# A change to a kernel

A Trainium2 kernel in Tile. Each change is traced through the code before it is run; then its result is given, and at the end why.

## The inputs

From the reference program:

~~~python
D_MODEL = 1024
BATCH = 1
SEQ = 256
DEPTH = 1
HEAD_DIM = 64
N_HEADS_DSA = (D_MODEL // 2) // HEAD_DIM
N_HEADS_MOBA = (D_MODEL // 2) // HEAD_DIM
W_DSA = N_HEADS_DSA * HEAD_DIM
W_MOBA = N_HEADS_MOBA * HEAD_DIM
N_IDX_HEADS = 4
IDX_DIM = 64
DSA_TOPK = 256
MOBA_BLOCK = 256
MOBA_TOPK = 3
D_FF = ((8 * D_MODEL // 3 + 255) // 256) * 256
D_PLE = 256
ROPE_THETA = 10000.0
EPS = 1e-6
DSA_Q_BLOCK = 128
MOBA_Q_BLOCK = 16
IN_SPLITS = (W_DSA, HEAD_DIM, HEAD_DIM, N_IDX_HEADS * IDX_DIM, IDX_DIM, N_IDX_HEADS,
             W_MOBA, W_MOBA, W_MOBA)
N_IN = sum(IN_SPLITS)
kernel_name = "hymba_dsa_moba_hybrid_layer"
_drawn_inputs = setup_inputs
def setup_inputs(seed: int = 0) -> dict:
    key = jax.random.key(seed)
    ks = jax.random.split(key, 16)
    f32 = jnp.float32
    nrm = lambda k, shape, fan_in: jax.random.normal(k, shape, f32) * (fan_in ** -0.5)
    gain = lambda k, n: 1.0 + 0.02 * jax.random.normal(k, (DEPTH, n), f32)
    return {
        "x": jax.random.normal(ks[0], (BATCH, SEQ, D_MODEL), f32),
        "p": jax.random.normal(ks[1], (DEPTH, BATCH, SEQ, D_PLE), f32),
        "g_attn": gain(ks[2], D_MODEL),
        "w_in": nrm(ks[3], (DEPTH, D_MODEL, N_IN), D_MODEL),
        "g_idx_k": gain(ks[4], IDX_DIM),
        "w_out": nrm(ks[5], (DEPTH, W_DSA + W_MOBA, D_MODEL), W_DSA + W_MOBA),
        "g_ffn": gain(ks[6], D_MODEL),
        "w_gate": nrm(ks[7], (DEPTH, D_MODEL, D_FF), D_MODEL),
        "w_up": nrm(ks[8], (DEPTH, D_MODEL, D_FF), D_MODEL),
        "w_down": nrm(ks[9], (DEPTH, D_FF, D_MODEL), D_FF),
        "g_ple": gain(ks[10], D_MODEL),
        "w_ple_gate": nrm(ks[11], (DEPTH, D_MODEL, D_MODEL), D_MODEL),
        "w_ple_proj": nrm(ks[12], (DEPTH, D_PLE, D_MODEL), D_PLE),
        "g_final": 1.0 + 0.02 * jax.random.normal(ks[13], (D_MODEL,), f32),
    }
def setup_inputs(seed=0):
    import zlib
    import numpy as np
    out = dict(_drawn_inputs(seed))
    spreads = {}
    factors = {'g_attn': 2.886, 'g_idx_k': 4.099, 'g_ffn': 4.084, 'g_ple': 8.0, 'g_final': 2.734}
    for name, (base, spread) in spreads.items():
        noise = np.random.default_rng([zlib.crc32(name.encode()), seed]).standard_normal(out[name].shape)
        drawn = base * np.exp(spread * noise) if base else spread * noise
        out[name] = __import__('jax').numpy.asarray(drawn.astype(out[name].dtype))
    for name, factor in factors.items():
        out[name] = (out[name] * factor).astype(out[name].dtype)
    return out
~~~

## The kernel

This version passes the check below.

~~~python
from contextlib import ExitStack
import concourse.bass as bass
import concourse.tile as tile
from concourse import mybir
from concourse.masks import make_identity
from concourse._compat import with_exitstack
F32 = mybir.dt.float32
F32R = mybir.dt.float32r
BF16 = mybir.dt.bfloat16
I32 = mybir.dt.int32
AF = mybir.ActivationFunctionType
ALU = mybir.AluOpType
AX = mybir.AxisListType
P = 128
D = 1024
KD = D // P
NT = 2
DFF = 2816
KF = DFF // P
NQ = 512
EPS = 1e-6
BIG = 1e30
NEG = -3.0e38
SENT = -3.3e38
TOPK = 64
LOOK = 3
WARM = 36
PF = {"g2": 0.375, "g3": 0.375, "g4": 0.25}
NS = 2
W0 = 452
AW = 1 + 256 + W0
URG = 100
IN_GROUPS = [(512, 964), (964, 1476), (1476, 1988), (1988, 2500), (0, 512)]
FF_BLOCKS = [(b * NQ, min(NQ, DFF - b * NQ)) for b in range((DFF + NQ - 1) // NQ)]
def _chunks():
    out = []
    order = [(1, k, 1) for k in range(NS)] + [(1, k, 2) for k in range(NS, KD, 2)]
    order += [(g, k, 4) for g in range(2, 5) for k in (0, 4)]
    out += [(f"g{g}", k, nk, IN_GROUPS[g][1] - IN_GROUPS[g][0], "w_in", IN_GROUPS[g][0]) for g, k, nk in order]
    out.append(("pp", 0, 2, D, "w_ple_proj", 0))
    out += [("wo", k0, 2, D, "w_out", 0) for k0 in (4, 6, 0, 2)]
    for b, (f0, fw) in enumerate(FF_BLOCKS):
        out += [(f"f{b}_{j}", k0, 4, fw, w, f0) for j, w in enumerate(("w_gate", "w_up")) for k0 in (0, 4)]
    out += [("wd", k0, 2, D, "w_down", 0) for k0 in range(0, KF, 2)]
    out += [(f"pg{c}", k0, 4, NQ, "w_ple_gate", c * NQ) for c in range(2) for k0 in (0, 4)]
    return out
CHUNKS = _chunks()
@with_exitstack
def layer_kernel(
    ctx: ExitStack,
    tc: tile.TileContext,
    xa: bass.AP,
    x: bass.AP,
    pT: bass.AP,
    w: bass.AP,
    g_k: bass.AP,
    g_ffn: bass.AP,
    g_ple: bass.AP,
    g_fin: bass.AP,
    cs: bass.AP,
    out: bass.AP,
):
    nc = tc.nc
    ctx.enter_context(tc.manual_schedule(engines={mybir.EngineType.PE}))
    cst = ctx.enter_context(tc.tile_pool(name="cst", bufs=1))
    wp = ctx.enter_context(tc.tile_pool(name="wp", bufs=3))
    act = ctx.enter_context(tc.tile_pool(name="act", bufs=1))
    sm = ctx.enter_context(tc.tile_pool(name="sm", bufs=2))
    ps_acc = ctx.enter_context(tc.tile_pool(name="ps_acc", bufs=4, space=bass.MemoryType.PSUM))
    ps_aux = ctx.enter_context(tc.tile_pool(name="ps_aux", bufs=4, space=bass.MemoryType.PSUM))
    def acc(name):
        return ps_acc.tile([P, NQ], F32, tag="acc", name=name)
    def aux(name):
        return ps_aux.tile([P, NQ], F32, tag="aux", name=name)
    chunks, off = [], 0
    for kind, k0, nk, width, _, _ in CHUNKS:
        n = P * nk * width
        chunks.append((kind, k0, w[off : off + n].rearrange("(p n) -> p n", p=P), nk, width))
        off += n
    index = {(c[0], c[1]): i for i, c in enumerate(chunks)}
    ready = {}
    state = {"hi": 0, "lo": 0}
    tiles = {}
    def load(upto):
        while state["hi"] <= min(upto, len(chunks) - 1):
            i = state["hi"]
            kind, k0, src, nk, cw = chunks[i]
            n = nk * cw
            if nk == 1:
                raw = a2.tile([P, n], F32, tag="pr", name=f"raw{i}", bufs=4)
            else:
                raw = wp.tile([P, 2048], F32, tag="raw", name=f"raw{i}")
            nc.sync.dma_start(raw[:, :n], src)
            if i == len(chunks) - 1:
                hi = state["ff"].tile([P, 2048], F32R, tag="hidH", name=f"hi{i}", bufs=1)
            elif nk == 1:
                hi = a2.tile([P, n], F32R, tag="rt2", name=f"hi{i}")
            else:
                hi = wp.tile([P, 2048], F32R, tag="hi", name=f"hi{i}")
            step = cw * max(1, min(nk, 1024 // cw))
            for o in range(0, n, step):
                nc.scalar.copy(hi[:, o : o + step], raw[:, o : o + step])
            tiles[i] = (raw, hi)
            state["hi"] += 1
    def split(upto):
        load(upto)
        while state["lo"] <= min(upto, len(chunks) - 1):
            i = state["lo"]
            kind, k0, src, nk, cw = chunks[i]
            n = nk * cw
            raw, hi = tiles.pop(i)
            if i == len(chunks) - 1:
                lo = state["ff"].tile([P, 2048], F32R, tag="hidL", name=f"lo{i}", bufs=1)
            elif nk == 1:
                lo = a2.tile([P, n], F32R, tag="r0", name=f"lo{i}")
            else:
                lo = wp.tile([P, 2048], F32R, tag="lo", name=f"lo{i}")
            step = cw * max(1, min(nk, 1024 // cw))
            np_ = int(PF.get(kind, 0) * n) // P * P
            if np_:
                nc.gpsimd.tensor_tensor(
                    lo[:, n - np_ : n], raw[:, n - np_ : n], hi[:, n - np_ : n].bitcast(F32), op=ALU.subtract
                )
            cuts = list(range(0, n - np_, step)) + [n - np_]
            for o, e in zip(cuts, cuts[1:]):
                nc.vector.tensor_tensor(
                    lo[:, o:e], raw[:, o:e], hi[:, o:e].bitcast(F32), op=ALU.subtract
                )
            ready[i] = (
                hi[:, :n].rearrange("p (k w) -> p k w", k=nk),
                lo[:, :n].rearrange("p (k w) -> p k w", k=nk),
            )
            state["lo"] += 1
    def need(kind, k0):
        i = index[(kind, k0)]
        load(i + LOOK)
        split(i)
        return ready[i]
    def mm3(ps, aH, aL, wH, wL, start, stop):
        nc.tensor.matmul(ps, aH, wH, start=start, stop=False)
        nc.tensor.matmul(ps, aH, wL, start=False, stop=False)
        nc.tensor.matmul(ps, aL, wH, start=False, stop=stop)
    def urgent():
        return tc.high_priority(offset=URG)
    def tsl(t):
        return slice(t * P, (t + 1) * P)
    def rsqrt(m, n, name):
        y = sm.tile([P, n], F32, tag=f"rs_y{n}", name=f"{name}_y", bufs=6)
        i = sm.tile([P, n], I32, tag=f"rs_i{n}", name=f"{name}_i")
        a = sm.tile([P, n], F32, tag=f"rs_a{n}", name=f"{name}_a")
        h = sm.tile([P, n], F32, tag=f"rs_h{n}", name=f"{name}_h")
        nc.vector.tensor_scalar(i, m.bitcast(I32), 1, None, op0=ALU.arith_shift_right)
        nc.vector.tensor_scalar(y.bitcast(I32), i, -1.0, float(0x5F3759DF), op0=ALU.mult, op1=ALU.add)
        nc.vector.tensor_scalar(h, m, -0.5, None, op0=ALU.mult)
        for _ in range(3):
            if n == 1:
                nc.vector.scalar_tensor_tensor(a, y, h, y, op0=ALU.mult, op1=ALU.mult)
            else:
                nc.vector.tensor_tensor(a, y, y, op=ALU.mult)
                nc.vector.tensor_tensor(a, a, h, op=ALU.mult)
            nc.vector.scalar_tensor_tensor(y, a, 1.5, y, op0=ALU.add, op1=ALU.mult)
        return y
    actx = ExitStack()
    at = actx.enter_context(tc.tile_pool(name="at", bufs=1))
    a2 = actx.enter_context(tc.tile_pool(name="a2", bufs=2))
    wz = wp.tile([P, P], BF16, tag="pTr", name="wz", bufs=1)
    nc.vector.memset(wz, 0.0)
    wps = aux("warm")
    for i in range(WARM):
        nc.tensor.matmul(wps[:, :P], wz, wz, start=i == 0, stop=i == WARM - 1)
    XH = act.tile([P, KD, 256], F32R, tag="XH", name="XH")
    XL = act.tile([P, KD, 256], F32R, tag="XL", name="XL")
    g0 = {}
    pair = {}
    def load_a(k):
        if k < NS:
            raw = a2.tile([P, AW], F32, tag="pT", name=f"a{k}", bufs=2)
            hi = a2.tile([P, W0], F32R, tag="lg", name=f"ahi{k}")
            lo = a2.tile([P, W0], F32R, tag="rel", name=f"alo{k}")
        else:
            if k % 2 == 0:
                pair["raw"] = wp.tile([P, 2048], F32, tag="raw", name=f"a{k}")
                pair["hi"] = wp.tile([P, 2048], F32R, tag="hi", name=f"ahi{k}")
                pair["lo"] = wp.tile([P, 2048], F32R, tag="lo", name=f"alo{k}")
            j = k % 2
            raw = pair["raw"][:, j * AW : (j + 1) * AW]
            hi = pair["hi"][:, j * W0 : (j + 1) * W0]
            lo = pair["lo"][:, j * W0 : (j + 1) * W0]
        nc.sync.dma_start(raw, xa[k * P * AW : (k + 1) * P * AW].rearrange("(p n) -> p n", p=P))
        gain, xk, wk = raw[:, 0:1], raw[:, 1:257], raw[:, 257:AW]
        nc.scalar.activation(XH[:, k, :], xk, AF.Copy, scale=gain)
        if k == 0:
            nc.vector.tensor_copy(hi, wk)
        else:
            nc.scalar.copy(hi, wk)
        nc.vector.scalar_tensor_tensor(
            XL[:, k, :], xk, gain, XH[:, k, :].bitcast(F32), op0=ALU.mult, op1=ALU.subtract
        )
        nc.vector.tensor_tensor(lo, wk, hi.bitcast(F32), op=ALU.subtract)
        g0[k] = (hi, lo)
    for k in range(KD):
        load_a(k)
        if k < NS:
            split(k)
    split(NS)
    h = act.tile([P, NT, D], F32, tag="h", name="h")
    nc.sync.dma_start(h, x)
    split(NS + 1)
    mm = sm.tile([P, 2 * NT], F32, tag="mm", name="mm")
    m_x = mm[:, 0:NT]
    ssx = sm.tile([P, NT], F32, tag="ssx", name="ssx")
    for t in range(NT):
        junk = wp.tile([P, D], BF16, tag="pTr", name=f"junk{t}", bufs=1)
        nc.scalar.activation(junk, h[:, t, :], AF.Square, accum_out=ssx[:, t : t + 1])
    split(NS + 2)
    load(NS + 3)
    cst_cs = cst.tile([P, NT, P], F32, tag="cs", name="cst_cs")
    nc.sync.dma_start(cst_cs, cs)
    gk = cst.tile([P, 64], F32, tag="gk", name="gk")
    nc.sync.dma_start(gk, g_k.partition_broadcast(P))
    ident = cst.tile([P, P], F32, tag="ident", name="ident")
    make_identity(nc, ident)
    ones = cst.tile([P, 1], F32, tag="ones", name="ones")
    nc.gpsimd.memset(ones, 1.0)
    with actx:
        cadd = at.tile([P, 256], F32, tag="cadd", name="cadd")
        init = at.tile([P, 256], F32, tag="init", name="init")
        for tl, fill in ((cadd, BIG), (init, NEG)):
            nc.gpsimd.memset(tl, 0.0)
            nc.gpsimd.affine_select(
                out=tl[:, P:256], in_=tl[:, P:256], pattern=[[-1, P]], compare_op=ALU.is_ge,
                fill=fill, base=0, channel_multiplier=1,
            )
        kcs = at.tile([P, NT, P], F32, tag="kcs", name="kcs")
        qcs = at.tile([P, NT, P], F32, tag="qcs", name="qcs")
        yH = act.tile([P, KD, 256], F32R, tag="yH", name="yH")
        yL = act.tile([P, KD, 256], F32R, tag="yL", name="yL")
        idxT = at.tile([P, 4, 256], F32, tag="idxT", name="idxT")
        qbT = at.tile([P, 4, 256], F32, tag="qbT", name="qbT")
        kbT = at.tile([P, 4, 256], F32, tag="kbT", name="kbT")
        qaT = at.tile([P, 4, 256], F32, tag="qaT", name="qaT")
        va = at.tile([P, NT, 64], F32, tag="va", name="va")
        vb = at.tile([P, NT, NQ], F32, tag="vb", name="vb")
        w4 = at.tile([P, NT, 4], F32, tag="w4", name="w4")
        dmask = at.tile([P, NT, 256], F32, tag="dmask", name="dmask")
        plan = {}
        def tick(*key):
            for f in plan.pop(key, ()):
                f()
        def piece(g, pss, k, ts):
            if g == 0:
                (wH, wL), r = g0[k], slice(None)
            else:
                c0 = max(c[1] for c in chunks if c[0] == f"g{g}" and c[1] <= k)
                wH, wL = need(f"g{g}", c0)
                wH, wL = wH[:, k - c0, :], wL[:, k - c0, :]
            width = wH.shape[1]
            for n, (aT, wT) in enumerate(((XH, wH), (XL, wH), (XH, wL)) if len(ts) > 1 else ((XH, wH), (XH, wL), (XL, wH))):
                for t in ts:
                    nc.tensor.matmul(
                        pss[t][:, :width], aT[:, k, tsl(t)], wT,
                        start=k == 0 and n == 0, stop=k == KD - 1 and n == 2,
                    )
        def group(g, pss, first=0):
            for i in range(first, KD):
                for k in (i - i % 2, i - i % 2 + 1):
                    piece(g, pss, k, (i % 2,))
                tick(f"g{g}", i)
        def rope(dst, src, tab, nh, name):
            t2 = a2.tile([P, 8, 64], F32, tag="rt2", name=f"{name}_t2")
            nc.vector.tensor_tensor(dst, src, tab[:, 0:64].unsqueeze(1).to_broadcast([P, nh, 64]), op=ALU.mult)
            nc.vector.tensor_tensor(
                t2[:, :nh, 0:32], src[:, :, 32:64], tab[:, 64:96].unsqueeze(1).to_broadcast([P, nh, 32]), op=ALU.mult
            )
            nc.vector.tensor_tensor(
                t2[:, :nh, 32:64], src[:, :, 0:32], tab[:, 96:128].unsqueeze(1).to_broadcast([P, nh, 32]), op=ALU.mult
            )
            nc.vector.tensor_tensor(dst, dst, t2[:, :nh, :], op=ALU.add)
        r0s = {}
        rxk = {}
        def rx_stats():
            nc.vector.tensor_scalar(m_x, ssx, 1.0 / D, EPS, op0=ALU.mult, op1=ALU.add)
            rx = rxk["rx"] = rsqrt(m_x, NT, "rx")
            for t in range(NT):
                nc.gpsimd.tensor_scalar(kcs[:, t, :], cst_cs[:, t, :], rx[:, t : t + 1], None, op0=ALU.mult)
                nc.gpsimd.tensor_scalar(
                    qcs[:, t, :], cst_cs[:, t, :], rx[:, t : t + 1], -0.125, op0=ALU.mult, op1=ALU.mult
                )
        def evac_g0(pss):
            mv = sm.tile([P, NT, 2], F32, tag="mv", name="mv", bufs=1)
            for t in range(NT):
                st = sm.tile([P, 6], F32, tag="st", name=f"st{t}")
                nc.vector.bn_stats(st, pss[t][:, 384:448])
                nc.vector.bn_aggr(mv[:, t, :], st)
            nc.vector.scalar_tensor_tensor(mm[:, NT : 2 * NT], m_x, EPS, mv[:, :, 1], op0=ALU.mult, op1=ALU.add)
            rx, sk = rxk["rx"], rsqrt(mm[:, NT : 2 * NT], NT, "sk")
            for t in range(NT):
                nc.scalar.activation(va[:, t, :], pss[t][:, 64:128], AF.Copy, scale=rx[:, t : t + 1])
                nc.vector.tensor_scalar(
                    w4[:, t, :], pss[t][:, 448:452], rx[:, t : t + 1], 0.0625, op0=ALU.mult, op1=ALU.mult
                )
            for t in range(NT):
                r0 = a2.tile([P, 8, 64], F32, tag="r0", name=f"r0_{t}")
                kn = sm.tile([P, 64], F32, tag="kn", name=f"kn{t}")
                kr = sm.tile([P, 64], F32, tag="kr", name=f"kr{t}")
                nc.vector.tensor_scalar(
                    kn, pss[t][:, 384:448], mv[:, t, 0:1], sk[:, t : t + 1], op0=ALU.subtract, op1=ALU.mult
                )
                nc.vector.tensor_tensor(kn, kn, gk, op=ALU.mult)
                rope(kr.unsqueeze(1), kn.unsqueeze(1), cst_cs[:, t, :], 1, f"ki{t}")
                nc.vector.tensor_copy(r0[:, 6:8, :], kr.unsqueeze(1).to_broadcast([P, 2, 64]))
                rope(r0[:, 0:6, :], pss[t][:, 0:384].rearrange("p (h d) -> p h d", d=64), kcs[:, t, :], 6, f"r0{t}")
                nc.vector.tensor_copy(r0[:, 1, :], r0[:, 0, :])
                r0s[t] = r0
        def transpose4(src, dstT, t, name):
            pt = aux(name)
            for b in range(4):
                nc.tensor.transpose(pt[:, b * P : (b + 1) * P], src[:, b * P : (b + 1) * P], ident)
            with urgent():
                nc.scalar.copy(dstT[:, :, tsl(t)], pt.rearrange("p (b n) -> p b n", b=4))
        def tp_idx(t):
            transpose4(r0s[t].rearrange("p h d -> p (h d)"), idxT, t, f"tidx{t}")
        ropes = {}
        def evac_rope(g, pss, tabs, name):
            for t in range(NT):
                r = a2.tile([P, 8, 64], F32, tag="r0", name=f"{name}{t}")
                rope(r, pss[t].rearrange("p (h d) -> p h d", d=64), tabs[:, t, :], 8, f"{name}{t}")
                ropes[(g, t)] = r
        def tp_rope(g, t, dstT):
            transpose4(ropes[(g, t)].rearrange("p h d -> p (h d)"), dstT, t, f"tr{g}{t}")
        scores = {}
        def qk_idx(t):
            n = (t + 1) * P
            s = scores[t] = a2.tile([P, 256], F32, tag="score", name=f"score{t}")
            off = 256 - n
            rels = []
            for e in range(2):
                ps = aux(f"qki{t}_{e}")
                r = slice(64 * e, 64 * e + 64)
                for i in range(2):
                    nc.tensor.matmul(
                        ps[:, i * n : (i + 1) * n], idxT[r, 1 + i, tsl(t)], idxT[r, 3, 0:n], start=True, stop=True
                    )
                rel = a2.tile([P, NQ], F32, tag="rel", name=f"rel{t}_{e}")
                nc.scalar.activation(rel[:, : 2 * n], ps[:, : 2 * n], AF.Relu)
                rels.append(rel)
            for hd in range(4):
                i = hd // 2
                prev = init[:, off:256] if hd == 0 else s[:, :n]
                nc.vector.scalar_tensor_tensor(
                    s[:, :n], rels[hd % 2][:, i * n : (i + 1) * n], w4[:, t, hd : hd + 1], prev, op0=ALU.mult, op1=ALU.add
                )
        def topk(t):
            n = (t + 1) * P
            off = 256 - n
            s = scores[t]
            m8 = sm.tile([P, 8], F32, tag="m8", name=f"m8_{t}")
            for _ in range(TOPK // 8):
                nc.vector.max(m8, s[:, :n])
                nc.vector.match_replace(s[:, :n], m8, s[:, :n], SENT)
            nc.vector.tensor_scalar(dmask[:, t, :n], s[:, :n], -3.2e38, BIG, op0=ALU.is_gt, op1=ALU.mult)
            nc.vector.tensor_tensor(dmask[:, t, :n], dmask[:, t, :n], cadd[:, off:256], op=ALU.max)
        class Unit:
            def __init__(self, kind, t, h0):
                self.kind, self.t, self.h0 = kind, t, h0
                self.n = (t + 1) * P
                self.nb = NQ // self.n
                self.name = f"{kind}{t}{h0}"
            def qk(self):
                t, n, nb = self.t, self.n, self.nb
                nh = 2 * nb
                pss = [aux(f"qk_{self.name}{e}") for e in range(2)]
                for i in range(nb):
                    for e in range(2):
                        r = slice(64 * e, 64 * e + 64)
                        pair = self.h0 // 2 + i
                        if self.kind == "a":
                            q, k = qaT[r, pair, tsl(t)], idxT[r, 0, 0:n]
                        else:
                            q, k = qbT[r, pair, tsl(t)], kbT[r, pair, 0:n]
                        nc.tensor.matmul(pss[e][:, i * n : (i + 1) * n], q, k, start=True, stop=True)
                mask = dmask[:, t, :n] if self.kind == "a" else cadd[:, 256 - n : 256]
                self.pr = []
                mn = sm.tile([P, 8], F32, tag="mn", name=f"mn_{self.name}", bufs=3)
                su = sm.tile([P, 8], F32, tag="su", name=f"su_{self.name}", bufs=3)
                rc = sm.tile([P, 8], F32, tag="rc", name=f"rc_{self.name}", bufs=3)
                for e in range(2):
                    ps = pss[e]
                    lg = a2.tile([P, NQ], F32, tag="lg", name=f"lg_{self.name}{e}")
                    pr = a2.tile([P, NQ], F32, tag="pr", name=f"pr_{self.name}{e}", bufs=4)
                    for i in range(nb):
                        sl = slice(i * n, (i + 1) * n)
                        j = e * nb + i
                        nc.vector.tensor_tensor_reduce(
                            lg[:, sl], ps[:, sl], mask, 1.0, 3.0e38, ALU.add, ALU.min, mn[:, j : j + 1]
                        )
                    for i in range(nb):
                        sl = slice(i * n, (i + 1) * n)
                        j = e * nb + i
                        nc.scalar.activation(
                            pr[:, sl], lg[:, sl], AF.Exp, bias=mn[:, j : j + 1], scale=-1.0, accum_out=su[:, j : j + 1]
                        )
                    je = slice(e * nb, (e + 1) * nb)
                    nc.vector.reciprocal(rc[:, je], su[:, je])
                    for i in range(nb):
                        sl = slice(i * n, (i + 1) * n)
                        j = e * nb + i
                        nc.vector.tensor_scalar(pr[:, sl], pr[:, sl], rc[:, j : j + 1], None, op0=ALU.mult)
                    self.pr.append(pr)
                self.pT = a2.tile([P, 2, NQ], F32, tag="pT", name=f"pT_{self.name}", bufs=2)
            def tp(self, e):
                pt = aux(f"pt_{self.name}{e}")
                for b in range(4):
                    nc.tensor.transpose(pt[:, b * P : (b + 1) * P], self.pr[e][:, b * P : (b + 1) * P], ident)
                with urgent():
                    nc.scalar.copy(self.pT[:, e, :], pt)
            def pv(self):
                t, nb = self.t, self.nb
                ns = t + 1
                pv = aux(f"pv_{self.name}")
                for i in range(nb):
                    for s in range(ns):
                        for e in range(2):
                            hd = self.h0 + 2 * i + e
                            v = va[:, s, :] if self.kind == "a" else vb[:, s, hd * 64 : (hd + 1) * 64]
                            b = i * ns + s
                            nc.tensor.matmul(
                                pv[64 * e : 64 * e + 64, i * P : (i + 1) * P],
                                v, self.pT[:, e, b * P : (b + 1) * P], start=s == 0, stop=s == ns - 1,
                            )
                k0 = (0 if self.kind == "a" else 4) + self.h0 // 2
                src = pv[:, : nb * P].rearrange("p (k n) -> p k n", k=nb)
                with urgent():
                    nc.scalar.copy(yH[:, k0 : k0 + nb, tsl(t)], src)
                    nc.vector.tensor_tensor(
                        yL[:, k0 : k0 + nb, tsl(t)], src, yH[:, k0 : k0 + nb, tsl(t)].bitcast(F32), op=ALU.subtract
                    )
        B = [Unit("b", t, h0) for t, h0 in ((0, 0), (1, 0), (1, 4))]
        A = [Unit("a", t, h0) for t, h0 in ((0, 0), (1, 0), (1, 4))]
        def at_tick(key, *fs):
            plan.setdefault(key, []).extend(fs)
        def tp(u, e):
            return lambda: u.tp(e)
        at_tick(("g2", 3), lambda: tp_idx(0))
        at_tick(("g2", 4), lambda: tp_idx(1))
        at_tick(("g2", 5), lambda: qk_idx(0))
        at_tick(("g2", 6), lambda: qk_idx(1))
        at_tick(("g2", 7), lambda: tp_rope(1, 0, qbT))
        at_tick(("g3", 0), lambda: tp_rope(1, 1, qbT))
        at_tick(("g3", 3), lambda: tp_rope(2, 0, kbT))
        at_tick(("g3", 4), lambda: tp_rope(2, 1, kbT))
        at_tick(("g3", 5), B[0].qk)
        at_tick(("g3", 7), B[1].qk)
        at_tick(("g4", 0), tp(B[0], 0))
        at_tick(("g4", 1), tp(B[0], 1))
        at_tick(("g4", 3), B[0].pv)
        at_tick(("g4", 3), B[2].qk)
        at_tick(("g4", 4), lambda: topk(0))
        at_tick(("g4", 7), lambda: topk(1))
        at_tick(("g4", 4), tp(B[1], 0))
        at_tick(("g4", 5), tp(B[1], 1))
        at_tick(("g4", 7), B[1].pv)
        at_tick(("pp", 0), tp(B[2], 0))
        at_tick(("pp", 1), tp(B[2], 1))
        at_tick(("pp", 2), lambda: tp_rope(4, 0, qaT))
        at_tick(("pp", 3), B[2].pv, lambda: tp_rope(4, 1, qaT))
        at_tick(("wb", 0), A[0].qk)
        at_tick(("wb", 2), A[1].qk)
        at_tick(("wb", 3), tp(A[0], 0))
        at_tick(("wb", 4), tp(A[0], 1))
        at_tick(("wb", 5), A[0].pv, A[2].qk)
        at_tick(("wb", 6), tp(A[1], 0))
        at_tick(("wb", 7), tp(A[1], 1))
        at_tick(("wa", 0), A[1].pv, tp(A[2], 0))
        at_tick(("wa", 1), tp(A[2], 1))
        at_tick(("wa", 2), A[2].pv)
        p0 = [aux(f"g0_{t}") for t in range(NT)]
        p1 = [acc(f"g1_{t}") for t in range(NT)]
        for k in range(KD):
            piece(0, p0, k, range(NT))
            if k < NS:
                piece(1, p1, k, range(NT))
        rx_stats()
        split(NS + 4)
        split(NS + 5)
        evac_g0(p0)
        group(1, p1, NS)
        rx = rxk["rx"]
        evac_rope(1, p1, qcs, "qb")
        p2 = [acc(f"g2_{t}") for t in range(NT)]
        group(2, p2)
        evac_rope(2, p2, kcs, "kb")
        p3 = [acc(f"g3_{t}") for t in range(NT)]
        group(3, p3)
        for t in range(NT):
            nc.scalar.activation(vb[:, t, :], p3[t], AF.Copy, scale=rx[:, t : t + 1])
        p4 = [acc(f"g4_{t}") for t in range(NT)]
        group(4, p4)
        evac_rope(4, p4, qcs, "qa")
        pp = act.tile([P, NT, D], F32, tag="pp", name="pp")
        pTr = wp.tile([P, 512], F32, tag="pTr", name="pTr", bufs=1)
        pTH = wp.tile([P, 2, 256], F32R, tag="pTH", name="pTH", bufs=1)
        pTL = wp.tile([P, 2, 256], F32R, tag="pTL", name="pTL", bufs=1)
        nc.sync.dma_start(pTr, pT)
        nc.scalar.copy(pTH.rearrange("p k n -> p (k n)"), pTr)
        nc.vector.tensor_tensor(
            pTL.rearrange("p k n -> p (k n)"), pTr, pTH.rearrange("p k n -> p (k n)").bitcast(F32), op=ALU.subtract
        )
        for t in range(NT):
            for c in range(2):
                ps = acc(f"pp{t}{c}")
                wH, wL = need("pp", 0)
                cc = slice(c * NQ, (c + 1) * NQ)
                for k in range(2):
                    mm3(ps, pTH[:, k, tsl(t)], pTL[:, k, tsl(t)], wH[:, k, cc], wL[:, k, cc], k == 0, k == 1)
                nc.scalar.copy(pp[:, t, cc], ps)
                tick("pp", 2 * t + c)
        po = {(t, c): acc(f"wo{t}{c}") for t in range(NT) for c in range(2)}
        def wo_mms(kk, t, c):
            wH, wL = need("wo", kk - kk % 2)
            cc = slice(c * NQ, (c + 1) * NQ)
            mm3(po[(t, c)], yH[:, kk, tsl(t)], yL[:, kk, tsl(t)], wH[:, kk % 2, cc], wL[:, kk % 2, cc], kk == 4, kk == 3)
        for kk in (4, 5, 6, 7):
            for t in range(NT):
                for c in range(2):
                    wo_mms(kk, t, c)
                tick("wb", 2 * (kk - 4) + t)
        i = 0
        for c in range(2):
            for kk in range(4):
                wo_mms(kk, 0, c)
                if kk % 2:
                    tick("wa", i)
                    i += 1
    gB = {}
    for nm, g in (("ffn", g_ffn), ("ple", g_ple), ("fin", g_fin)):
        gB[nm] = act.tile([P, D], F32, tag="gB", name=f"gB{nm}", bufs=2)
        nc.sync.dma_start(gB[nm], g.partition_broadcast(P))
    ff = state["ff"] = ctx.enter_context(tc.tile_pool(name="ff", bufs=2))
    hgs = {}
    def pre(t, c, g, ps):
        cc = slice(c * NQ, (c + 1) * NQ)
        with urgent():
            nc.vector.tensor_tensor(h[:, t, cc], h[:, t, cc], ps, op=ALU.add)
        hg = act.tile([P, NQ], F32, tag="hg", name=f"hg_{g}{t}{c}", bufs=3)
        with urgent():
            nc.vector.tensor_tensor(hg, h[:, t, cc], gB[g][:, cc], op=ALU.mult)
        hgs[(t, c)] = hg
    def trn(t, c, XHn, XLn, name):
        hg = hgs[(t, c)]
        pt = aux(f"ht_{name}{t}{c}")
        for b in range(4):
            nc.tensor.transpose(pt[:, b * P : (b + 1) * P], hg[:, b * P : (b + 1) * P], ident)
        pv = pt.rearrange("p (b n) -> p b n", b=4)
        kk = slice(4 * c, 4 * c + 4)
        with urgent():
            nc.scalar.copy(XHn[:, kk, tsl(t)], pv)
            nc.vector.tensor_tensor(XLn[:, kk, tsl(t)], pv, XHn[:, kk, tsl(t)].bitcast(F32), op=ALU.subtract)
    FH = act.tile([P, KD, 256], F32R, tag="XH", name="FH")
    FL = act.tile([P, KD, 256], F32R, tag="XL", name="FL")
    for c in range(2):
        pre(0, c, "ffn", po[(0, c)])
    for kk in range(4):
        wo_mms(kk, 1, 0)
    trn(0, 0, FH, FL, "f")
    pre(1, 0, "ffn", po[(1, 0)])
    for kk in range(4):
        wo_mms(kk, 1, 1)
        if kk == 1:
            trn(0, 1, FH, FL, "f")
    pre(1, 1, "ffn", po[(1, 1)])
    def rstd_h(t, name):
        s1 = sm.tile([P, 1], F32, tag="ss1", name=f"ss_{name}{t}")
        m1 = sm.tile([P, 1], F32, tag="m1", name=f"m_{name}{t}")
        sqt = ff.tile([P, D], BF16, tag="sqt", name=f"sq_{name}{t}", bufs=1)
        nc.scalar.activation(sqt, h[:, t, :], AF.Square, accum_out=s1)
        nc.vector.tensor_scalar(m1, s1, 1.0 / D, EPS, op0=ALU.mult, op1=ALU.add)
        return rsqrt(m1, 1, f"{name}{t}")
    hidH = ff.tile([P, KF, 256], F32R, tag="hidH", name="hidH", bufs=1)
    hidL = ff.tile([P, KF, 256], F32R, tag="hidL", name="hidL", bufs=1)
    rf = {0: rstd_h(0, "f")}
    def hid_T(b, t, hid, w):
        nb = w // P
        pt = aux(f"hidt{b}{t}")
        for i in range(nb):
            nc.tensor.transpose(pt[:, i * P : (i + 1) * P], hid[:, i * P : (i + 1) * P], ident)
        pv = pt[:, :w].rearrange("p (b n) -> p b n", b=nb)
        kk = slice(4 * b, 4 * b + nb)
        nc.scalar.copy(hidH[:, kk, tsl(t)], pv)
        nc.vector.tensor_tensor(hidL[:, kk, tsl(t)], pv, hidH[:, kk, tsl(t)].bitcast(F32), op=ALU.subtract)
    pend = []
    for b, (f0, w) in enumerate(FF_BLOCKS):
        pgu = {}
        for j in range(2):
            for t in range(NT):
                ps = acc(f"ff{b}{t}{j}")
                for k in range(KD):
                    wH, wL = need(f"f{b}_{j}", k - k % 4)
                    mm3(
                        ps[:, :w], FH[:, k, tsl(t)], FL[:, k, tsl(t)], wH[:, k % 4, :], wL[:, k % 4, :],
                        k == 0, k == KD - 1,
                    )
                    if (b, j, t) == (0, 0, 0) and k in (4, 7):
                        trn(1, int(k == 7), FH, FL, "f")
                pgu[(j, t)] = ps
                if b == 0 and (j, t) == (0, 0):
                    rf[1] = rstd_h(1, "f")
                if pend:
                    hid_T(*pend.pop(0))
                if j == 0:
                    sg = ff.tile([P, NQ], F32, tag="sg", name=f"sg{b}{t}", bufs=3)
                    nc.scalar.activation(sg[:, :w], ps[:, :w], AF.Silu, scale=rf[t])
                    pgu[("s", t)] = sg
                else:
                    hid = ff.tile([P, NQ], F32, tag="hid", name=f"hid{b}{t}", bufs=3)
                    nc.vector.scalar_tensor_tensor(
                        hid[:, :w], ps[:, :w], rf[t], pgu[("s", t)][:, :w], op0=ALU.mult, op1=ALU.mult
                    )
                    pend.append((b, t, hid, w))
    pd = {(t, c): acc(f"wd{t}{c}") for t in range(NT) for c in range(2)}
    TAILK = KF - 4
    def wd_mms(k, t, c):
        wH, wL = need("wd", k - k % 2)
        cc = slice(c * NQ, (c + 1) * NQ)
        mm3(pd[(t, c)], hidH[:, k, tsl(t)], hidL[:, k, tsl(t)], wH[:, k % 2, cc], wL[:, k % 2, cc], k == 0, k == KF - 1)
    for k in range(TAILK):
        for t in range(NT):
            for c in range(2):
                wd_mms(k, t, c)
        if k == 4:
            hid_T(*pend.pop(0))
    UH = act.tile([P, KD, 256], F32R, tag="XH", name="UH")
    UL = act.tile([P, KD, 256], F32R, tag="XL", name="UL")
    for t in range(NT):
        for c in range(2):
            for k in range(TAILK, KF):
                wd_mms(k, t, c)
                if (t, c, k) == (1, 1, TAILK + 1):
                    trn(0, 1, UH, UL, "u")
            pre(t, c, "ple", pd[(t, c)])
            if (t, c) == (1, 0):
                trn(0, 0, UH, UL, "u")
    ru = {0: rstd_h(0, "u")}
    def ple_mms(t, c, ps, o, w, hook=None):
        for k in range(KD):
            wH, wL = need(f"pg{c}", k - k % 4)
            mm3(
                ps[:, :w], UH[:, k, tsl(t)], UL[:, k, tsl(t)], wH[:, k % 4, o : o + w], wL[:, k % 4, o : o + w],
                k == 0, k == KD - 1,
            )
            if hook:
                hook(k)
    def ple_evac(t, f0, w, ps, prev):
        cc = slice(f0, f0 + w)
        sg = ff.tile([P, NQ], F32, tag="sg", name=f"sgp{t}{f0}", bufs=3)
        nc.scalar.activation(sg[:, :w], ps[:, :w], AF.Sigmoid, scale=ru[t])
        nc.vector.tensor_tensor(sg[:, :w], sg[:, :w], pp[:, t, cc], op=ALU.mult)
        nc.vector.tensor_tensor(h[:, t, cc], h[:, t, cc], sg[:, :w], op=ALU.add)
        sqt = ff.tile([P, NQ], F32, tag="hid", name=f"sq_o{t}{f0}", bufs=3)
        s3 = sm.tile([P, 1], F32, tag="s3", name=f"s3{t}{f0}")
        if prev is None:
            nc.scalar.activation(sqt[:, :w], h[:, t, cc], AF.Square, accum_out=s3)
        else:
            nc.vector.tensor_tensor_reduce(
                sqt[:, :w], h[:, t, cc], h[:, t, cc], 1.0, prev, ALU.mult, ALU.add, s3
            )
        if not (t == 1 and f0 >= NQ):
            nc.gpsimd.tensor_tensor(h[:, t, cc], h[:, t, cc], gB["fin"][:, cc], op=ALU.mult)
        return s3
    def hook(k):
        if k in (4, 7):
            trn(1, int(k == 7), UH, UL, "u")
    eps = cst.tile([P, 1], F32, tag="eps", name="eps")
    nc.gpsimd.memset(eps, EPS)
    ps = acc("pg00")
    ple_mms(0, 0, ps, 0, NQ, hook)
    ru[1] = rstd_h(1, "u")
    sp = ple_evac(0, 0, NQ, ps, None)
    ps = acc("pg01")
    ple_mms(0, 1, ps, 0, NQ)
    sp = ple_evac(0, NQ, NQ, ps, sp)
    s0 = sp
    ps = acc("pg10")
    ple_mms(1, 0, ps, 0, NQ)
    with tc.manual_schedule(engines={mybir.EngineType.PE, mybir.EngineType.Activation, mybir.EngineType.DVE}):
        sp = ple_evac(1, 0, NQ, ps, None)
        m = sm.tile([P, 1], F32, tag="m3", name="m30")
        nc.vector.tensor_scalar(m, s0, 1.0 / D, EPS, op0=ALU.mult, op1=ALU.add)
        r = rsqrt(m, 1, "o0")
        for j in range(2):
            ps = acc(f"pg11{j}")
            ple_mms(1, 1, ps, j * 256, 256)
            sp = ple_evac(1, NQ + j * 256, 256, ps, sp)
            if j == 0:
                for a in (0, NQ):
                    nc.scalar.activation(h[:, 0, a : a + NQ], h[:, 0, a : a + NQ], AF.Copy, scale=r)
                    nc.sync.dma_start(out[tsl(0), a : a + NQ], h[:, 0, a : a + NQ])
        rt = sm.tile([P, 1], F32, tag="m3", name="rt")
        nc.scalar.activation(rt, sp, AF.Sqrt, bias=eps, scale=1.0 / D)
        r = sm.tile([P, 1], F32, tag="m3r", name="r1")
        nc.vector.reciprocal(r, rt)
        nc.vector.scalar_tensor_tensor(h[:, 1, NQ:], h[:, 1, NQ:], r, gB["fin"][:, NQ:], op0=ALU.mult, op1=ALU.mult)
        nc.sync.dma_start(out[tsl(1), NQ:], h[:, 1, NQ:])
        nc.scalar.activation(h[:, 1, :NQ], h[:, 1, :NQ], AF.Copy, scale=r)
        nc.scalar.dma_start(out[tsl(1), :NQ], h[:, 1, :NQ])
_INS = ["xa", "x", "pT", "w", "g_k", "g_ffn", "g_ple", "g_fin", "cs"]
_OUTS = [((256, D), "float32")]
def _tables():
    import numpy as np
    inv = (np.float64(10000.0) ** (-np.arange(32) / 32)).astype(np.float32)
    ang = (np.arange(256, dtype=np.float32)[:, None] * inv[None, :]).astype(np.float64)
    c, s = np.cos(ang).astype(np.float32), np.sin(ang).astype(np.float32)
    tab = np.concatenate([c, c, -s, s], axis=1)
    return np.ascontiguousarray(tab.reshape(2, P, P).transpose(1, 0, 2))
def _pack(inputs):
    import numpy as np
    a = {k: np.asarray(v) for k, v in inputs.items()}
    def rows(w):
        return np.ascontiguousarray(w.reshape(-1, P, w.shape[-1]).transpose(1, 0, 2))
    xT = a["x"][0].T.reshape(KD, P, 256)
    gT = a["g_attn"][0].reshape(KD, P, 1)
    w0 = a["w_in"][0][:, IN_GROUPS[0][0] : IN_GROUPS[0][1]].reshape(KD, P, W0)
    flat = [
        rows(a[name][0][k0 * P : (k0 + nk) * P, c0 : c0 + width]).ravel() for _, k0, nk, width, name, c0 in CHUNKS
    ]
    return {
        "xa": np.ascontiguousarray(np.concatenate([gT, xT, w0], axis=2)).ravel(),
        "x": rows(a["x"][0]),
        "pT": rows(np.ascontiguousarray(a["p"][0, 0].T)).reshape(P, -1),
        "w": np.concatenate(flat),
        "g_k": a["g_idx_k"][0],
        "g_ffn": a["g_ffn"][0],
        "g_ple": a["g_ple"][0],
        "g_fin": a["g_final"],
        "cs": _tables(),
    }
def kernel(**inputs):
    import numpy as _np
    import concourse.bacc as _bacc
    import concourse.tile as _tile
    from concourse import mybir as _mybir
    from concourse.bass_utils import run_bass_kernel_spmd as _run
    packed = _pack(inputs)
    nc = _bacc.Bacc("TRN2", target_bir_lowering=False, num_devices=1)
    arrays, args = {}, []
    for name in _INS:
        a = _np.ascontiguousarray(packed[name])
        arrays[f"in_{name}_dram"] = a
        args.append(nc.dram_tensor(f"in_{name}_dram", a.shape, _mybir.dt.from_np(a.dtype), kind="ExternalInput").ap())
    for i, (shape, dtype) in enumerate(_OUTS):
        dt = _mybir.dt.from_np(_np.dtype(dtype))
        args.append(nc.dram_tensor(f"out_{i}_dram", shape, dt, kind="ExternalOutput").ap())
    with _tile.TileContext(nc) as tc:
        layer_kernel(tc, *args)
    r = _run(nc, [arrays], core_ids=[0])
    return r.results[0]["out_0_dram"].reshape(1, 256, D)
~~~

## The check

Each version is built for the chip and then run in the instruction-level simulator with its race detector on. The run must end, and the outputs must be finite and agree with the reference within bounds. A version can fail by a data race, a semaphore race, a deadlock, NaN or inf, wrong values, a read of memory that it has not written, or a refusal by the build. The simulator fills memory that was never written with NaN and refuses most reads of bytes that still belong to an earlier tile. Tile gives a tile its slot at its first write; tiles of one tag take their slots in the order in which the code first writes them, while other ready work may be reordered; a deadlock over slots is found when the kernel is built.

## Change 1, to the kernel above

~~~diff
--- before.py
+++ after.py
@@ -25,7 +25,6 @@
 TOPK = 64
 LOOK = 3
 WARM = 36
-PF = {"g2": 0.375, "g3": 0.375, "g4": 0.25}
 NS = 2
 W0 = 452
 AW = 1 + 256 + W0
@@ -116,13 +115,8 @@
             else:
                 lo = wp.tile([P, 2048], F32R, tag="lo", name=f"lo{i}")
             step = cw * max(1, min(nk, 1024 // cw))
-            np_ = int(PF.get(kind, 0) * n) // P * P
-            if np_:
-                nc.gpsimd.tensor_tensor(
-                    lo[:, n - np_ : n], raw[:, n - np_ : n], hi[:, n - np_ : n].bitcast(F32), op=ALU.subtract
-                )
-            cuts = list(range(0, n - np_, step)) + [n - np_]
-            for o, e in zip(cuts, cuts[1:]):
+            for o in range(0, n, step):
+                e = o + step
                 nc.vector.tensor_tensor(
                     lo[:, o:e], raw[:, o:e], hi[:, o:e].bitcast(F32), op=ALU.subtract
                 )
@@ -202,22 +196,20 @@
         load_a(k)
         if k < NS:
             split(k)
-    split(NS)
+    split(NS + 2)
     h = act.tile([P, NT, D], F32, tag="h", name="h")
     nc.sync.dma_start(h, x)
-    split(NS + 1)
+    cst_cs = cst.tile([P, NT, P], F32, tag="cs", name="cst_cs")
+    nc.sync.dma_start(cst_cs, cs)
+    gk = cst.tile([P, 64], F32, tag="gk", name="gk")
+    nc.sync.dma_start(gk, g_k.partition_broadcast(P))
     mm = sm.tile([P, 2 * NT], F32, tag="mm", name="mm")
     m_x = mm[:, 0:NT]
     ssx = sm.tile([P, NT], F32, tag="ssx", name="ssx")
     for t in range(NT):
         junk = wp.tile([P, D], BF16, tag="pTr", name=f"junk{t}", bufs=1)
         nc.scalar.activation(junk, h[:, t, :], AF.Square, accum_out=ssx[:, t : t + 1])
-    split(NS + 2)
     load(NS + 3)
-    cst_cs = cst.tile([P, NT, P], F32, tag="cs", name="cst_cs")
-    nc.sync.dma_start(cst_cs, cs)
-    gk = cst.tile([P, 64], F32, tag="gk", name="gk")
-    nc.sync.dma_start(gk, g_k.partition_broadcast(P))
     ident = cst.tile([P, P], F32, tag="ident", name="ident")
     make_identity(nc, ident)
     ones = cst.tile([P, 1], F32, tag="ones", name="ones")
@@ -238,7 +230,7 @@
         idxT = at.tile([P, 4, 256], F32, tag="idxT", name="idxT")
         qbT = at.tile([P, 4, 256], F32, tag="qbT", name="qbT")
         kbT = at.tile([P, 4, 256], F32, tag="kbT", name="kbT")
-        qaT = at.tile([P, 4, 256], F32, tag="qaT", name="qaT")
+        r0b = at.tile([P, NT, 8, 64], F32, tag="qaT", name="r0b")
         va = at.tile([P, NT, 64], F32, tag="va", name="va")
         vb = at.tile([P, NT, NQ], F32, tag="vb", name="vb")
         w4 = at.tile([P, NT, 4], F32, tag="w4", name="w4")
@@ -278,37 +270,35 @@
             nc.vector.tensor_tensor(dst, dst, t2[:, :nh, :], op=ALU.add)
         r0s = {}
         rxk = {}
-        def rx_stats():
-            nc.vector.tensor_scalar(m_x, ssx, 1.0 / D, EPS, op0=ALU.mult, op1=ALU.add)
-            rx = rxk["rx"] = rsqrt(m_x, NT, "rx")
-            for t in range(NT):
-                nc.gpsimd.tensor_scalar(kcs[:, t, :], cst_cs[:, t, :], rx[:, t : t + 1], None, op0=ALU.mult)
-                nc.gpsimd.tensor_scalar(
-                    qcs[:, t, :], cst_cs[:, t, :], rx[:, t : t + 1], -0.125, op0=ALU.mult, op1=ALU.mult
-                )
         def evac_g0(pss):
             mv = sm.tile([P, NT, 2], F32, tag="mv", name="mv", bufs=1)
             for t in range(NT):
                 st = sm.tile([P, 6], F32, tag="st", name=f"st{t}")
                 nc.vector.bn_stats(st, pss[t][:, 384:448])
                 nc.vector.bn_aggr(mv[:, t, :], st)
+            nc.vector.tensor_scalar(m_x, ssx, 1.0 / D, EPS, op0=ALU.mult, op1=ALU.add)
             nc.vector.scalar_tensor_tensor(mm[:, NT : 2 * NT], m_x, EPS, mv[:, :, 1], op0=ALU.mult, op1=ALU.add)
-            rx, sk = rxk["rx"], rsqrt(mm[:, NT : 2 * NT], NT, "sk")
+            rr = rsqrt(mm, 2 * NT, "rx")
+            rx, sk = rr[:, 0:NT], rr[:, NT : 2 * NT]
+            rq = sm.tile([P, NT], F32, tag="rq", name="rq", bufs=1)
+            nc.vector.tensor_scalar(rq, rx, -0.125, None, op0=ALU.mult)
+            rxk["rx"] = rx
             for t in range(NT):
+                nc.scalar.activation(kcs[:, t, :], cst_cs[:, t, :], AF.Copy, scale=rx[:, t : t + 1])
+            for t in range(NT):
+                nc.scalar.activation(qcs[:, t, :], cst_cs[:, t, :], AF.Copy, scale=rq[:, t : t + 1])
                 nc.scalar.activation(va[:, t, :], pss[t][:, 64:128], AF.Copy, scale=rx[:, t : t + 1])
                 nc.vector.tensor_scalar(
                     w4[:, t, :], pss[t][:, 448:452], rx[:, t : t + 1], 0.0625, op0=ALU.mult, op1=ALU.mult
                 )
             for t in range(NT):
-                r0 = a2.tile([P, 8, 64], F32, tag="r0", name=f"r0_{t}")
+                r0 = r0b[:, t, :, :]
                 kn = sm.tile([P, 64], F32, tag="kn", name=f"kn{t}")
-                kr = sm.tile([P, 64], F32, tag="kr", name=f"kr{t}")
                 nc.vector.tensor_scalar(
                     kn, pss[t][:, 384:448], mv[:, t, 0:1], sk[:, t : t + 1], op0=ALU.subtract, op1=ALU.mult
                 )
                 nc.vector.tensor_tensor(kn, kn, gk, op=ALU.mult)
-                rope(kr.unsqueeze(1), kn.unsqueeze(1), cst_cs[:, t, :], 1, f"ki{t}")
-                nc.vector.tensor_copy(r0[:, 6:8, :], kr.unsqueeze(1).to_broadcast([P, 2, 64]))
+                rope(r0[:, 6:8, :], kn.unsqueeze(1).to_broadcast([P, 2, 64]), cst_cs[:, t, :], 2, f"ki{t}")
                 rope(r0[:, 0:6, :], pss[t][:, 0:384].rearrange("p (h d) -> p h d", d=64), kcs[:, t, :], 6, f"r0{t}")
                 nc.vector.tensor_copy(r0[:, 1, :], r0[:, 0, :])
                 r0s[t] = r0
@@ -402,10 +392,8 @@
                         )
                     je = slice(e * nb, (e + 1) * nb)
                     nc.vector.reciprocal(rc[:, je], su[:, je])
-                    for i in range(nb):
-                        sl = slice(i * n, (i + 1) * n)
-                        j = e * nb + i
-                        nc.vector.tensor_scalar(pr[:, sl], pr[:, sl], rc[:, j : j + 1], None, op0=ALU.mult)
+                    p3 = pr.rearrange("p (i n) -> p i n", i=nb)
+                    nc.vector.tensor_tensor(p3, p3, rc[:, je].unsqueeze(2).to_broadcast([P, nb, n]), op=ALU.mult)
                     self.pr.append(pr)
                 self.pT = a2.tile([P, 2, NQ], F32, tag="pT", name=f"pT_{self.name}", bufs=2)
             def tp(self, e):
@@ -441,29 +429,26 @@
             plan.setdefault(key, []).extend(fs)
         def tp(u, e):
             return lambda: u.tp(e)
-        at_tick(("g2", 3), lambda: tp_idx(0))
-        at_tick(("g2", 4), lambda: tp_idx(1))
-        at_tick(("g2", 5), lambda: qk_idx(0))
-        at_tick(("g2", 6), lambda: qk_idx(1))
-        at_tick(("g2", 7), lambda: tp_rope(1, 0, qbT))
-        at_tick(("g3", 0), lambda: tp_rope(1, 1, qbT))
-        at_tick(("g3", 3), lambda: tp_rope(2, 0, kbT))
-        at_tick(("g3", 4), lambda: tp_rope(2, 1, kbT))
-        at_tick(("g3", 5), B[0].qk)
-        at_tick(("g3", 7), B[1].qk)
-        at_tick(("g4", 0), tp(B[0], 0))
-        at_tick(("g4", 1), tp(B[0], 1))
-        at_tick(("g4", 3), B[0].pv)
-        at_tick(("g4", 3), B[2].qk)
-        at_tick(("g4", 4), lambda: topk(0))
-        at_tick(("g4", 7), lambda: topk(1))
-        at_tick(("g4", 4), tp(B[1], 0))
-        at_tick(("g4", 5), tp(B[1], 1))
-        at_tick(("g4", 7), B[1].pv)
-        at_tick(("pp", 0), tp(B[2], 0))
-        at_tick(("pp", 1), tp(B[2], 1))
-        at_tick(("pp", 2), lambda: tp_rope(4, 0, qaT))
-        at_tick(("pp", 3), B[2].pv, lambda: tp_rope(4, 1, qaT))
+        at_tick(("g3", 0), lambda: tp_idx(0))
+        at_tick(("g3", 1), lambda: tp_idx(1))
+        at_tick(("g3", 2), lambda: tp_rope(1, 0, qbT))
+        at_tick(("g3", 3), lambda: tp_rope(1, 1, qbT))
+        at_tick(("g3", 4), lambda: qk_idx(0))
+        at_tick(("g3", 5), lambda: qk_idx(1))
+        at_tick(("g3", 7), lambda: tp_rope(2, 0, kbT))
+        at_tick(("g4", 0), lambda: tp_rope(2, 1, kbT))
+        at_tick(("g4", 1), B[0].qk)
+        at_tick(("g4", 3), B[1].qk)
+        at_tick(("g4", 5), tp(B[0], 0))
+        at_tick(("g4", 6), tp(B[0], 1))
+        at_tick(("g4", 6), B[2].qk)
+        at_tick(("g4", 7), lambda: topk(0), B[0].pv)
+        at_tick(("pp", 0), tp(B[1], 0))
+        at_tick(("pp", 0), lambda: topk(1))
+        at_tick(("pp", 1), tp(B[1], 1))
+        at_tick(("pp", 2), B[1].pv, tp(B[2], 0))
+        at_tick(("pp", 3), tp(B[2], 1), lambda: tp_rope(4, 0, qaT))
+        at_tick(("wb", 0), B[2].pv, lambda: tp_rope(4, 1, qaT))
         at_tick(("wb", 0), A[0].qk)
         at_tick(("wb", 2), A[1].qk)
         at_tick(("wb", 3), tp(A[0], 0))
@@ -480,10 +465,9 @@
             piece(0, p0, k, range(NT))
             if k < NS:
                 piece(1, p1, k, range(NT))
-        rx_stats()
+        split(NS + 3)
+        evac_g0(p0)
         split(NS + 4)
-        split(NS + 5)
-        evac_g0(p0)
         group(1, p1, NS)
         rx = rxk["rx"]
         evac_rope(1, p1, qcs, "qb")
@@ -495,6 +479,7 @@
         for t in range(NT):
             nc.scalar.activation(vb[:, t, :], p3[t], AF.Copy, scale=rx[:, t : t + 1])
         p4 = [acc(f"g4_{t}") for t in range(NT)]
+        qaT = at.tile([P, 4, 256], F32, tag="qaT", name="qaT")
         group(4, p4)
         evac_rope(4, p4, qcs, "qa")
         pp = act.tile([P, NT, D], F32, tag="pp", name="pp")
~~~

### Trace

**Step 1. Hunks in order.**
- `PF` is deleted. In `split`, the Pool share of each `lo` goes and DVE does it all; `e = o + step` replaces `cuts`. Tags: raw, hi, lo.
- `split(NS)`, `split(NS + 1)` and `split(NS + 2)` merge ahead of the `h` DMA. The `cs` and `gk` DMAs move up.
- `at` tag `qaT` (bufs=1) first holds `r0b`. The `qaT` tile is made after `p4`.
- `rx_stats` is gone. `evac_g0` calls `rsqrt(mm, 4)`, adds `rq`, fills `kcs`/`qcs` on ScalarE, and writes `r0b` with the key rope straight into rows 6:8.
- Softmax: one broadcast multiply over `pr`.
- The plan is shifted later by several ticks.
- After g0: `split(5)`, `evac_g0`, `split(6)`.

**Step 2. Does `e = o + step` overrun n?** Cases:
- nk=1, width 512: n=512, step=512.
- nk=2, width 512: n=1024, step=1024.
- nk=4, width 512: n=2048, step=1024.
- nk=2, width 1024: n=2048, step=1024.
- Last FF block, width 2816-2560=256, nk=4: n=1024, step=256*4=1024.

Every n divides, so each `lo` is written over exactly [0,n). `PF` has no other reader. The subtraction is the same on DVE.

**Step 3. Weight slots.** Chunks 0,1 are single g1; 2,3,4 are g1 k=2,4,6; 5,6 g2; 7,8 g3; 9,10 g4; 11 pp. The three wp slots first carry the a-pairs k=2,4,6. `lo2..lo4` therefore wait for `piece(0, ...)` matmuls, which need `alo` and `ahi` with `XH` and `XL`. `lo5` from `split(NS + 3)` takes lo2's slot, freed by group 1 at k=2,3. Does group 1 need anything behind it? It reads lo2..lo4 and has no ticks. Even if DVE ran strictly in code order, lo5 would wait on group 1 k=3 and lo6 on k=5, and neither matmul waits for `evac_g0`. `hi5` on ScalarE waits for hi2's readers likewise. No cycle. At g3, `need` loads up to 10: raw10 waits for lo7's subtraction, which waits for lo4's readers, already past.

**Step 4. Early statistics.** `mm[:, 0:2]` is written by `nc.vector.tensor_scalar(m_x, ssx, ...)`, and cols 2:4 by the `scalar_tensor_tensor` with `mv[:, :, 1]`, both before `rsqrt(mm, 2 * NT, "rx")`. All four columns are written. In `rsqrt`, n=4 takes the two `tensor_tensor` branch, with tags rs_*4 replacing rs_*2. The name `rx` is a slice of `rr`, whose slot in rs_y4 has no later claimant. Value check: `rq` is rx times -0.125, an exact power of two, so `qcs` equals the old product. `kcs` is cs times rx as before. ScalarE Copy with a [P,1] scale and SBUF operands is legal. `cst_cs` is DMA-written before; Tile supplies the wait, including same-engine ones.

**Step 5. `r0b`.** Shape [128,2,8,64] is 4096 bytes per partition, and `qaT` [128,4,256] is 4096 too. Writers per t: rows 6:8 by the rope with nh=2, rows 0:6 by the rope with nh=6, then row 1 copied from row 0. All 8 rows are written. With `src` = kn broadcast to [P,2,64], `src[:, :, 32:64]` is kn 32:64 twice; `t2[:, :2, :]` is written in both halves and then added. This equals the old `kr` copied twice. Broadcast inputs are read with step 0 and the output has none. Both SBUF inputs start at partition 0.

**Step 6. Does `qaT` overwrite `r0b` too early, or block?** `r0b` is last read by `tp_idx(1)` at (g3,1). `qaT` is first written at (pp,3) by `tp_rope(4, 0, qaT)`. The lambda looks the name up when called, after `qaT = at.tile(...)` has run. Unit.qk kind "a" starts at (wb,0). Slot order r0b, qaT is the order of first writes.

**Step 7. r0 tag, two slots.** lo0, lo1, then qb0, qb1, kb0, kb1, qa0, qa1. qb waits for g1 k=0,1 matmuls, done with g0. kb0 waits for `tp_rope(1,0)` at (g3,2), kb1 for (g3,3). acc slots: g1 {1,2}, g2 {3,4}, g3 {1,2}, g4 {3,4}. Group 3 needs g1 evacuated by qb, so it can reach ticks 2 and 3. kb0 then frees g2_0; `tp_rope(2,0)` is at (g3,7), and g4 starts after. g4_1 needs kb1, free since (g3,3). qa0 waits for (g3,7), qa1 for (g4,0); pp10 and pp11 reuse the g4 banks after them. All waits point backwards on the PE order.

**Step 8. aux tag, four banks.** In order: warm, g0_0, g0_1, tidx0, tidx1, tr10, tr11, qki0_0, qki0_1, qki1_0, qki1_1, tr20, tr21, qkB0 x2, qkB1 x2, ptB0 x2, qkB2 x2, pvB0, ptB1 x2, pvB1, ptB2 x2, tr40, pvB2, tr41, qkA0 x2. tr10 takes g0_0's bank, freed by `evac_g0`. qkB2_0 needs qkB1_0 read into lg; lg has two slots freed by exps. Those exps write pr, with four slots: B1's are slots 3,4. B2's prs need tp(B0,0) at (g4,5) and tp(B0,1) at (g4,6), listed before `B[2].qk` in the same tick. ptB1_1 waits for qkB2_0's DVE read, which depends on those past transposes only. No cycle is found.

**Step 9. pT and A units.** pT_B2 takes B0's slot: B0.pv at (g4,7), tp(B2,0) at (pp,2). pT_A0 takes B1's: B1.pv is at (pp,2). pT_A1 takes B2's: pv at (wb,0), tp(A1,0) at (wb,6). A0's prs need B1's transposes at (pp,0) and (pp,1). These hold.

**Step 10. Is each operand written before its reader in code?** B0.qk (g4,1) reads kbT t=0 from (g3,7). B1.qk (g4,3) reads n=256, with t=1 from (g4,0). qbT comes from (g3,2),(g3,3). qk_idx(0) at (g3,4) follows both tp_idx. vb is written after group 3, and pv comes at (g4,7). topk(1) at (pp,0) precedes A's mask reads. The sharpest case is B2.pv, delayed to (wb,0), after `wo_mms(4, 0, c)`. That reads yH[4], t=0, from B0 (k 4..7). kk=4,5 at t=1 come from B1 (pp,2). B2 writes k=6,7 at t=1, first read at kk=6, well after tick 0. `tp_rope(4,1)` also precedes A[0].qk and A[1].qk.

**Step 11. Broadcast multiply.** t=0: nb=4, n=128; t=1: nb=2, n=256; both give 512. `rc[:, je]` has nb columns, matching j=e*nb+i. In place, element onto the same element. tensor_tensor has no 2-port mode, so the split-half overlap hazard does not arise. The `p3` here is local to `qk`.

**Step 12. Weighing.** No fault was found. The riskiest new access is `qaT` sharing a slot with `r0b`, closed by `at_tick(("g3", 1), lambda: tp_idx(1))` long before (pp,3). Next is the late B2.pv, closed by the kk=6 order. The residual risk is builder handling of the sliced broadcast view. The forecast is a pass.

Verdict before the run: it passes the check (chance of passing: 88 in 100).

### Result

The version passed the check.

## Why change 1 passed

A near version deadlocked:

~~~text
DeadlockException: Deadlock detected!
Tile qb0_434 (needed by I-436, InstTensorTensor from kernel.py::263) is waiting for a slot of tag 'r0' of pool 'a2' (bufs=2); all of that tag's slots are held by r0_0_355, r0_1_370.
Tile g3_0_518 (needed by I-528, InstMatmult from kernel.py::252) is waiting for a slot of tag 'acc' of pool 'ps_acc' (bufs=4); all of that tag's slots are held by g1_0_255, g1_1_256, g2_0_446, g2_1_447.
Tile hi10_522 (needed by I-523, InstTensorCopy from kernel.py::101) is waiting for a slot of tag 'hi' of pool 'wp' (bufs=3); all of that tag's slots are held by hi7_419, hi8_450, hi9_479.
[cut]
~~~

From that version to this one:

~~~diff
--- before.py
+++ after.py
@@ -231,5 +231,5 @@
         qbT = at.tile([P, 4, 256], F32, tag="qbT", name="qbT")
         kbT = at.tile([P, 4, 256], F32, tag="kbT", name="kbT")
-        qaT = at.tile([P, 4, 256], F32, tag="qaT", name="qaT")
+        r0b = at.tile([P, NT, 8, 64], F32, tag="qaT", name="r0b")
         va = at.tile([P, NT, 64], F32, tag="va", name="va")
         vb = at.tile([P, NT, NQ], F32, tag="vb", name="vb")
@@ -293,5 +293,5 @@
                 )
             for t in range(NT):
-                r0 = a2.tile([P, 8, 64], F32, tag="r0", name=f"r0_{t}")
+                r0 = r0b[:, t, :, :]
                 kn = sm.tile([P, 64], F32, tag="kn", name=f"kn{t}")
                 nc.vector.tensor_scalar(
@@ -480,4 +480,5 @@
             nc.scalar.activation(vb[:, t, :], p3[t], AF.Copy, scale=rx[:, t : t + 1])
         p4 = [acc(f"g4_{t}") for t in range(NT)]
+        qaT = at.tile([P, 4, 256], F32, tag="qaT", name="qaT")
         group(4, p4)
         evac_rope(4, p4, qcs, "qa")
~~~

The easiest break was the key tiles' wait for their transposes, now `at_tick(("g3", 0), lambda: tp_idx(0))` and `("g3", 1)`. Those ticks come after the first group-3 matmuls on the manually ordered PE queue. Group 3 needs `acc` slots, four in all, held by g1 and g2. The g1 pair is freed only by `evac_rope(1, p1, qcs, "qb")`.

In the near version `r0 = a2.tile([P, 8, 64], F32, tag="r0", ...)` kept both `r0` slots until `tp_idx`. The message shows it: `qb0_434` waits while `r0_0_355` and `r0_1_370` hold the tag, and `g3_0_518` waits while g1 and g2 hold `acc`. So qb0 needs `tp_idx(0)`, which is behind a group-3 matmul that needs qb's evacuation. `hi10_522` waiting behind `hi7_419` is likely a consequence.

Here `r0 = r0b[:, t, :, :]` takes the keys out of that tag. `r0b` uses the one `qaT` slot of pool `at`, and `qaT` is first written at `("pp", 3)`, after `tp_idx(1)`. The qb tiles then take the slots of lo0 and lo1, whose readers are finished. The deciding rule comes from the message and the code: a tile waits for a slot of its tag until a holder's last reader is done, and PE order is fixed by `manual_schedule`.

On a chip. No chip run of this version is shown, and a pass in the simulator leaves that open.

The trace in hindsight. The forecast was right. Step 7 decided it, listing the `r0` tag without the key tiles and following qb to the g1 banks; step 6 closed the shared `qaT` slot.

Step 3 is false in "At g3, `need` loads up to 10": that holds for chunk 7, but `need("g3", 4)` is chunk 8 and loads up to 11.

Step 8 is false in "B1's are slots 3,4" as a count: raw0 and raw1 use tag `pr` first, so B1's are the fifth and sixth tiles of the tag. Neither error alters the outcome.

The result settles step 12's doubt about the sliced broadcast view, as far as the build and simulator go.

To carry over. When transposes are moved later in a fixed PE order, check for each source tile whether the next tiles of its tag must be written to free the PSUM slots that the matmuls before those transposes need.
